# A change to a kernel

A Trainium2 kernel in Tile. Each change is traced through the code before it is run; then its result is given, and at the end why.

## The inputs

From the reference program:

~~~python
D_MODEL = 1024
BATCH = 1
SEQ = 1024
DEPTH = 1
DEC_BATCH = 1
DEC_SEQ = 64
PAST_LEN = 128
CHUNK = 64
EPS = 1e-6
ROPE_THETA = 10000.0
N_HEADS_A = 8
N_KV_A = 2
GROUP_A = N_HEADS_A // N_KV_A
HD_A = 64
D_ATT_A = N_HEADS_A * HD_A
D_KV_A = N_KV_A * HD_A
N_IDX_HEADS = 8
D_IDX = 32
D_QIDX = N_IDX_HEADS * D_IDX
IDX_SCALE = (N_IDX_HEADS * D_IDX) ** -0.5
TOPK_MAX = 256
Q_BLOCK = 128
POOL_WINDOWS = (2, 4, 8, 16)
N_POOL_GROUPS = 4
POOL_GROUP = 128
D_POOL = N_POOL_GROUPS * POOL_GROUP
POOL_HIST = 15
N_MEM = 256
N_HEADS_M = 4
HD_M = 128
D_MEM_ATT = N_HEADS_M * HD_M
N_BRANCH = 3
D_FF = -(-(8 * D_MODEL) // (3 * 256)) * 256
IN_WIDTHS = (D_ATT_A, D_KV_A, D_KV_A, D_QIDX, D_IDX, N_IDX_HEADS, D_POOL, D_MEM_ATT, N_BRANCH * D_MODEL)
D_IN = D_ATT_A + 2 * D_KV_A + D_QIDX + D_IDX + N_IDX_HEADS + D_POOL + D_MEM_ATT + N_BRANCH * D_MODEL
kernel_name = 'hybrid_dsa_pool_memory_streaming_step'
_drawn_inputs = setup_inputs
def setup_inputs(seed: int = 0) -> dict:
    key = jax.random.key(seed)
    ks = jax.random.split(key, 32)
    f32 = jnp.float32
    L = DEPTH
    def nrm(k, shape, scale):
        return jax.random.normal(k, shape, f32) * scale
    def gain(k, shape):
        return 1.0 + 0.1 * jax.random.normal(k, shape, f32)
    return {
        'x_prompt': nrm(ks[0], (BATCH, SEQ, D_MODEL), 1.0),
        'x_sample': nrm(ks[1], (DEC_BATCH, DEC_SEQ, D_MODEL), 1.0),
        'mem_prompt': nrm(ks[2], (BATCH, N_MEM, D_MODEL), 1.0),
        'cache_a_k': nrm(ks[3], (L, DEC_BATCH, PAST_LEN, N_KV_A, HD_A), 1.0),
        'cache_a_v': nrm(ks[4], (L, DEC_BATCH, PAST_LEN, N_KV_A, HD_A), 1.0),
        'cache_idx_k': nrm(ks[5], (L, DEC_BATCH, PAST_LEN, D_IDX), 1.0),
        'cache_pool': nrm(ks[6], (L, DEC_BATCH, POOL_HIST, D_POOL), 1.0),
        'cache_mem_k': nrm(ks[7], (L, DEC_BATCH, N_MEM, N_HEADS_M, HD_M), 1.0),
        'cache_mem_v': nrm(ks[8], (L, DEC_BATCH, N_MEM, N_HEADS_M, HD_M), 1.0),
        'g_mix': gain(ks[9], (L, D_MODEL)),
        'w_in': nrm(ks[10], (L, D_MODEL, D_IN), D_MODEL ** -0.5),
        'g_qa': gain(ks[11], (L, HD_A)),
        'g_ka': gain(ks[12], (L, HD_A)),
        'g_kidx': gain(ks[13], (L, D_IDX)),
        'g_qm': gain(ks[14], (L, HD_M)),
        'g_mem': gain(ks[15], (L, D_MODEL)),
        'w_mem_kv': nrm(ks[16], (L, D_MODEL, 2 * D_MEM_ATT), D_MODEL ** -0.5),
        'g_km': gain(ks[17], (L, HD_M)),
        'w_pool': nrm(ks[18], (L, N_POOL_GROUPS, POOL_GROUP, POOL_GROUP), POOL_GROUP ** -0.5),
        's_pool': gain(ks[19], (L, D_POOL)),
        'w_oa': nrm(ks[20], (L, D_ATT_A, D_MODEL), D_ATT_A ** -0.5),
        'w_ob': nrm(ks[21], (L, D_POOL, D_MODEL), D_POOL ** -0.5),
        'w_om': nrm(ks[22], (L, D_MEM_ATT, D_MODEL), D_MEM_ATT ** -0.5),
        'w_out': nrm(ks[23], (L, D_MODEL, D_MODEL), D_MODEL ** -0.5),
        'g_ffn': gain(ks[24], (L, D_MODEL)),
        'w_gate': nrm(ks[25], (L, D_MODEL, D_FF), D_MODEL ** -0.5),
        'w_up': nrm(ks[26], (L, D_MODEL, D_FF), D_MODEL ** -0.5),
        'w_down': nrm(ks[27], (L, D_FF, D_MODEL), D_FF ** -0.5),
    }
def setup_inputs(seed=0):
    import zlib
    import numpy as np
    out = dict(_drawn_inputs(seed))
    spreads = {}
    factors = {'g_qa': 4.926, 'g_qm': 8.0}
    for name, (base, spread) in spreads.items():
        noise = np.random.default_rng([zlib.crc32(name.encode()), seed]).standard_normal(out[name].shape)
        drawn = base * np.exp(spread * noise) if base else spread * noise
        out[name] = jnp.asarray(drawn.astype(out[name].dtype))
    for name, factor in factors.items():
        out[name] = (out[name] * factor).astype(out[name].dtype)
    return out
~~~

## The kernel

This version passes the check below. Parts that the changes do not touch are left out, as marked.

~~~python
from contextlib import ExitStack, nullcontext
import concourse.bass as bass
import concourse.tile as tile
from concourse import mybir
from concourse._compat import with_exitstack
from concourse.masks import make_identity
F32 = mybir.dt.float32
F32R = mybir.dt.float32r
AF = mybir.ActivationFunctionType
OP = mybir.AluOpType
AX = mybir.AxisListType
PSUM = bass.MemoryType.PSUM
DRAM = bass.MemoryType.DRAM
D = 1024
KT = D // 128
# ... lines 16 to 18 left out
T = SEQ + DEC
NB = 9
TS = [(b * 128, min(128, T - b * 128)) for b in range(NB)]
CH = [(0, 364), (364, 362), (726, 362)]
FCH = [(0, 256), (256, 256), (512, 256), (768, 320)]
OCH = [(0, 384), (384, 384), (768, 320)]
SETS = [(0, 512), (512, 576)]
ACH = [(0, 384), (384, 352), (736, 352)]
# ... lines 27 to 42 left out
def encoder_step(ctx: ExitStack, tc: tile.TileContext, a: dict, o: list):
    nc = tc.nc
    V, A, G, PE, SP = nc.vector, nc.scalar, nc.gpsimd, nc.tensor, nc.sync
    const = ctx.enter_context(tc.tile_pool(name="const", bufs=1))
    wp = ctx.enter_context(tc.tile_pool(name="wp", bufs=1))
    wl = ctx.enter_context(tc.tile_pool(name="wl", bufs=1))
    dram = ctx.enter_context(tc.tile_pool(name="dram", bufs=1, space=DRAM))
# ... lines 50 to 62 left out
        SP.dma_start(dst, bass.AP(tensor=src.tensor, offset=src.offset + off, ap=[[0, 128], [1, n]]))
# ... lines 64 to 73 left out
        return V.tensor_tensor(lo, src, hi.bitcast(F32), op=OP.subtract)
# ... lines 75 to 82 left out
    def split_tiles():
        return [wl.tile([128, 1024], F32R, name=nm, tag=nm, bufs=2) for nm in ("whi", "wlo")]
    def wblock(src, shape, raw=None, hl_=None):
        n = 1
        for s in shape:
            n *= s
        letters = "abc"[:len(shape)]
        pat = f"p ({' '.join(letters)}) -> p {' '.join(letters)}"
        kw = {l: s for l, s in zip(letters, shape)}
        raw = (raw_tile() if raw is None else raw)[:, :n]
        hi, lo = [t[:, :n] for t in (hl_ or split_tiles())]
        if src is not None:
            SP.dma_start(raw.rearrange(pat, **kw), src)
        round_hi(hi, raw)
        lo_of(lo, raw, hi)
        return hi.rearrange(pat, **kw), lo.rearrange(pat, **kw)
    def matmul3(ps, pairs, low_last=False):
        prods = [[(lh, rh), (lh, rl), (ll, rh)] for lh, ll, rh, rl in pairs]
        if low_last:
            prods = [[q for p in prods for q in p[:2]], [p[2] for p in prods]]
        prods = [q for p in prods for q in p]
        for i, (l, r) in enumerate(prods):
            PE.matmul(ps, l, r, start=i == 0, stop=i == len(prods) - 1)
    def rstd(r, ss, inv):
        G.tensor_scalar(r, ss, inv, EPS, op0=OP.mult, op1=OP.add)
        return G.tensor_tensor(r, r, mhalf[:r.shape[0], :r.shape[1]], op=OP.pow)
    def transpose_split(src, n, hi, lo):
# ... lines 110 to 116 left out
        return h_.ins, l_.ins, t_.ins
# ... lines 118 to 125 left out
    def rope(pool, out, src, n, heads, hd, C, S):
# ... lines 127 to 133 left out
        V.tensor_tensor(out, t1, t2, op=OP.add)
    def token_major(w, b, n_out):
        t0, n = TS[b]
        ps = mm()[:n, :n_out]
        matmul3(ps, [(hh[:, k, t0:t0 + n], hl[:, k, t0:t0 + n], w[0][:, k], w[1][k]) for k in range(KT)])
        return ps
    def tm_weights(pool, src, n, given=None):
# ... lines 141 to 146 left out
        for k0 in range(0, KT, step):
            k1 = min(KT, k0 + step)
            raw = wp.tile([128, 1024], F32, name="raw", tag="raw", bufs=3)[:, :(k1 - k0) * n]
            raw = raw.rearrange("p (k j) -> p k j", j=n)
            SP.dma_start(raw, src[:, k0:k1])
            round_hi(hi[:, k0:k1], raw)
            if given:
                lo_of(lo[k0 // step], raw, hi[:, k0:k1])
            else:
                lo_of(lo_all[:, k0:k1], raw, hi[:, k0:k1])
# ... lines 157 to 160 left out
        c = chunks_of(n)
        return ps.rearrange("p (c x) -> p c x", x=512)[:, :len(c), :c[0][1]]
    def as_view(t, n):
        return t.rearrange("p (c x) -> p c x", x=chunks_of(n)[0][1])
    side_m = dram.tile([KT, 2, 128, T], F32, name="side_m")
    side_a = dram.tile([KT, 2, 128, T], F32, name="side_a")
    gate_b = dram.tile([KT, 128, T], F32, name="gate_b")
    q_a = dram.tile([T, 512], F32, name="q_a")
    q_m = dram.tile([T, 512], F32, name="q_m")
    k_t = dram.tile([128, 2, 2, SEQ + PAST + DEC], F32, name="k_t")
# ... lines 171 to 177 stand in the diff
        return wp.tile([128, 1024], F32, name="raw", tag="raw", bufs=3)
    def head_norm(pool, ps, n, heads, hd, out):
        junk = pool.tile([128, 128], F32, name="hjunk", tag="hjunk", bufs=1)
        ss = pool.tile([128, heads], F32, name="hss", tag="hss", bufs=2)
        for h in range(heads):
            A.activation(junk[:n, :hd], ps[:, h * hd:(h + 1) * hd], AF.Square, accum_out=ss[:n, h:h + 1])
        r = pool.tile([128, heads], F32, name="hr", tag="hr", bufs=2)
        rstd(r[:n], ss[:n], 1.0 / hd)
        pv = ps.rearrange("p (h d) -> p h d", h=heads)
        V.tensor_tensor(out, pv, r[:n, :, None].to_broadcast([n, heads, hd]), op=OP.mult)
    def gate_block(w, xh_, xl_, ps, low_last=False):
# ... lines 189 to 197 left out
    def fraw():
        return fil.tile([128, 1024], F32, name="fraw", tag="fraw", bufs=1)
    def fgate(f):
        return wblock(a["w_gates"][f], (KT, 128), fraw())
    def fps(cn):
        return psum[0].tile([128, 512], F32, name="fl", tag="fl", bufs=n_fl[0])[:, :cn]
    def fsig(w, c0, cn, low_last=False):
        ps = fps(cn)
        gate_block(w, hh[:, :, c0:c0 + cn], hl[:, :, c0:c0 + cn], ps, low_last)
        sg = fil.tile([128, 384], F32, name="fsg", tag="fsg", bufs=FSG + FPT)[:, :cn]
        A.activation(sg, ps, AF.Tanh, scale=0.5)
# ... lines 209 to 212 left out
    with tc.tile_pool(name="xphase", bufs=1) as xp:
# ... lines 214 to 220 left out
        SP.dma_start(grow, bass.AP(tensor=a["g_mix"].tensor, offset=a["g_mix"].offset, ap=[[D, 1], [1, D]]))
        one_row = xp.tile([1, 128], F32, name="one_row")
        V.memset(one_row, 1.0)
        for c in (0, 512):
            ps = mm()
            gm_mm = PE.matmul(ps, one_row, grow[:, c:c + 512], start=True, stop=True).ins
            V.tensor_copy(gmix[:, c:c + 512], ps)
        with tc.issue_after(gm_mm):
            for _ in range(4):
                PE.matmul(spin, ident_r, wide_r, start=True, stop=True)
        for b in range(NB):
            t0, n = TS[b]
            xt = raw_tile() if b in (3, 4) else xp.tile([128, D], F32, name="xt", tag="xt", bufs=3)
            ldx.append(SP.dma_start(xt[:n], xrows(b)).ins)
            if b == 2:
                raws = [fraw(), raw_tile()]
                for f, raw in zip((8, 9), raws):
                    SP.dma_start(raw.rearrange("p (k j) -> p k j", k=KT), a["w_gates"][f])
                first.extend(split_tiles() for _ in raws)
                with tc.issue_after(sc_):
                    for (hi, lo), raw in zip(first, raws):
                        G.tensor_scalar(hi, raw, 1.0, 1.0, op0=OP.mult, op1=OP.mult)
            junk = xp.tile([128, D], F16, name="xjunk", tag="xjunk", bufs=1)
            ss = xp.tile([128, 1], F32, name="ss", tag="ss", bufs=3)
            with tc.issue_after(his[b - 2] if b < 5 else his[b - 3]) if b > 2 else nullcontext():
# ... lines 246 to 248 left out
            with tc.issue_after(wlo8) if b == 3 else tc.issue_after(lows[5 if b == 8 else b // 2 * 2 - 1]) if b > 1 else nullcontext():
                sc_ = V.scalar_tensor_tensor(xt[:n], xt[:n], r[:n], gmix[:n], op0=OP.mult, op1=OP.mult).ins
            if b in (2, 3):
                with tc.issue_after(sc_):
                    (hi, lo), raw = first[b - 2], raws[b - 2]
                    wlo8 = lo_of(lo, raw, hi).ins
            for l, k in zip((his, lows, trs), transpose_split(xt, n, hh[:, :, t0:t0 + n], hl[:, :, t0:t0 + n])):
                l.append(k)
            if b == 0:
                for _ in range(3):
                    PE.matmul(spin, ident_r, hh[:, 0:4, t0:t0 + n], start=True, stop=True)
    first[:] = [[t.rearrange("p (k j) -> p k j", k=KT) for t in w] for w in first]
    with tc.issue_after(ldx[-1]):
# ... lines 262 to 264 left out
    V.tensor_scalar(spool_c, spool_c, 0.5, None, op0=OP.mult)
    if True:
# ... lines 267 to 269 left out
        for k in (ldx[4], lows[7]):
            idx_c.enter_context(tc.issue_after(k))
# ... lines 272 to 287 left out
        with tc.issue_after(ldx[4]):
            SP.dma_start(ck, a["cache_idx_k"])
        ck_c = ExitStack()
        for k in (his[5], lows[5]):
            ck_c.enter_context(tc.issue_after(k))
# ... lines 293 to 328 left out
        def idx_scores(b, qt, wv):
# ... lines 330 to 332 left out
            for h in range(HI):
# ... lines 334 to 336 left out
                    PE.matmul(ps[:n, :cn], qt[:, h, :n], kstack[:, k0 + c:k0 + c + cn], start=True, stop=True)
                    A.activation(rl[:n, c:c + cn], ps[:n, :cn], AF.Relu)
                if h == 0:
                    V.tensor_scalar(score[b][:n], rl[:n, :nk], wv[:n, 0:1], None, op0=OP.mult)
                else:
                    s_ = V.scalar_tensor_tensor(score[b][:n], rl[:n, :nk], wv[:n, h:h + 1], score[b][:n],
                                                op0=OP.mult, op1=OP.add).ins
            return s_
        def prepare(i):
            raw = prep.tile([128, 1024], F32, name="praw", tag="praw", bufs=2)
# ... lines 347 to 353 stand in the diff
                SP.dma_start(w_pre[i, j], t.bitcast(F32))
        prep_c = tc.tile_pool(name="prep", bufs=1)
        prep = prep_c.__enter__()
        pj, tq = {}, {}
        for b in range(NB + 3):
            if b < NB:
                pj[b] = idx_proj(b)
            if 0 <= b - 1 < NB:
                tq[b - 1] = idx_trans(b - 1, *pj[b - 1])
# ... lines 363 to 369 stand in the diff
    with tc.tile_pool(name="mem", bufs=1) as mp:
        gmem = mp.tile([128, D], F32, name="gmem")
        bcast_row(gmem, a["g_mem"], 0, D)
        gkm = mp.tile([128, 128], F32, name="gkm")
        bcast_row(gkm, a["g_km"], 0, 128)
        mh = mp.tile([128, KT, 256], F32R, name="mh")
        ml = mp.tile([128, KT, 256], F32R, name="ml")
        for i in range(2):
            xt = raw_tile()
            SP.dma_start(xt, a["mem_prompt"][i * 128:(i + 1) * 128])
            h = row_norm(mp, xt, 128, gmem)
            transpose_split(h, 128, mh[:, :, i * 128:(i + 1) * 128], ml[:, :, i * 128:(i + 1) * 128])
        for c in range(4):
            w = tm_weights(mp, a["w_mem_kv"][c], 256)
            for i in range(2):
                ts = slice(i * 128, (i + 1) * 128)
                ps = mm()[:, :256]
                matmul3(ps, [(mh[:, k, ts], ml[:, k, ts], w[0][:, k], w[1][k]) for k in range(KT)])
# ... lines 388 to 390 left out
                if c < 2:
                    head_norm(mp, ps, 128, 2, 128, kv)
                    V.tensor_tensor(kv, kv, gkm[:, None, :].to_broadcast([128, 2, 128]), op=OP.mult)
                    SP.dma_start(o[6][ts, cs], kf)
                    SP.dma_start(mem_k[ts, cs], kf)
                else:
                    A.copy(kf, ps)
                    SP.dma_start(o[7][ts, cs], kf)
                    SP.dma_start(mem_v[ts, cs], kf)
    bp_c = tc.tile_pool(name="bmix", bufs=1)
    bp = bp_c.__enter__()
    bh = bp.tile([128, 4, T], F32R, name="bh")
    bl = bp.tile([128, 4, T], F32R, name="bl")
    if True:
# ... lines 405 to 413 left out
        if True:
# ... lines 415 to 430 left out
            def pooled(g, ph, pl):
                for c0, cn in CH:
                    c1 = c0 + cn
                    ps = mm()[:, :cn]
                    matmul3(ps, [(pwh[:, g], pwl[:, g], ph[:, c0:c1], pl[:, c0:c1])])
                    A.activation(bh[:, g, c0:c1], ps, AF.Copy, scale=spool_c[:, g:g + 1])
                    V.scalar_tensor_tensor(bl[:, g, c0:c1], ps, spool_c[:, g:g + 1], bh[:, g, c0:c1].bitcast(F32),
                                           op0=OP.mult, op1=OP.subtract)
            wait = []
            for g, win in enumerate(WINDOWS):
                wh, wlo = wblock(a["w_ub"][g], (KT, 128), None, ub_tiles())
# ... lines 442 to 444 left out
                for c0, cn in CH:
# ... lines 446 to 451 left out
                if wait:
                    pooled(*wait.pop())
# ... lines 454 to 461 left out
                while step < win:
                    nxt = pp.tile([128, E_], F32, name="pw", tag="pw", bufs=2)
                    for d0 in range(0, E_, PIECE):
                        e0, e1 = max(d0, 2 * step - 1), min(d0 + PIECE, E_)
                        G.tensor_tensor(nxt[:, e0:e1], cur[:, e0:e1], cur[:, e0 - step:e1 - step], op=OP.add)
# ... lines 467 to 476 left out
                wait.append((g, ph, pl))
    with tc.tile_pool(name="qm", bufs=1) as tp:
        for half in range(2):
            given = (pp.tile([128, KT, 256], F32R, name="qmhi", tag="ub", bufs=1),
                     [pp.tile([128, E_], F32R, name="qmlo", tag="pw", bufs=2)[:, :1024].rearrange("p (k j) -> p k j", j=256)
                      for _ in range(2)])
            w = tm_weights(tp, a["w_qm"][half], 256, given)
            for b in range(NB):
                if half == 0 and b == 4:
                    pooled(*wait.pop())
# ... lines 487 to 493 left out
    with tc.tile_pool(name="qa", bufs=1) as qp:
# ... lines 495 to 548 left out
            vf = kr[:n, 2:].rearrange("p h d -> p (h d)")
            SP.dma_start(o[2][t0:t0 + n] if b < 8 else o[8], kf)
            SP.dma_start(o[3][t0:t0 + n] if b < 8 else o[9], vf)
            SP.dma_start(v_a[t0:t0 + n], vf)
            kd = key_split(kr[:n, :2], n)
            if last:
                keys_t(*last)
            last = (kd, n, t0 if b < 8 else SEQ + PAST)
        keys_t(*last)
    def fill_gate(base, dst, f0=0, f1=KT):
        for f in range(f0, f1):
# ... lines 560 to 570 stand in the diff
                ps = fps(cn)
# ... lines 572 to 596 stand in the diff
    for c0, cn in FCH:
        xh_, xl_ = hh[:, :, c0:c0 + cn], hl[:, :, c0:c0 + cn]
        pss = [fps(cn) for _ in first]
        for j, (s, x_) in enumerate(((0, xh_), (0, xl_), (1, xh_))):
            with tc.issue_after(trs[c0 // 128 + 3]) if j == 2 and c0 < 768 else nullcontext():
                for w, ps in zip(first, pss):
                    for k in range(KT):
                        PE.matmul(ps, w[s][:, k], x_[:, k], start=j == 0 and k == 0, stop=j == 2 and k == KT - 1)
        for f, ps in enumerate(pss):
# ... lines 606 to 611 stand in the diff
    MS = 128 ** -0.5
    if True:
        moh, mol = bh, bl
        gp_c = tc.tile_pool(name="gp", bufs=1)
        gp = gp_c.__enter__()
        with tc.tile_pool(name="matw", bufs=1) as mp:
            def mem_softmax(ps, n):
                pv = ps[:n].rearrange("p (h m) -> p h m", h=2)
                mx = mp.tile([128, 2], F32, name="mx", tag="mx", bufs=3)[:n]
                V.tensor_reduce(mx, pv, axis=AX.X, op=OP.max)
# ... lines 622 to 653 left out
            for half in range(2):
# ... lines 655 to 678 left out
                def values_of(t, ex, pp_):
# ... lines 680 to 696 left out
                    ts = slice((t - 1) * 128, (t + 1) * 128)
                    A.copy(moh[:, hs2, ts], pv)
                    lo_of(mol[:, hs2, ts], pv, moh[:, hs2, ts])
                def sample(t):
# ... lines 701 to 705 left out
                    if t == 2:
# ... lines 707 to 709 left out
                        sm_.append(qs)
                    if t == 4:
# ... lines 712 to 715 left out
                        sm_.append(mem_softmax(lg, 64))
                    if t == 6:
# ... lines 718 to 720 left out
                        sm_.append(pT)
# ... lines 722 to 739 left out
    rest = [(f, ci) for f in range(KT) for ci in (1, 0)]
    fill_gate(0, side_a[:, 0], 0, 8)
    for _ in range(1):
        fill_om(*rest.pop(0))
    kv_c = tc.tile_pool(name="kvp", bufs=1)
    kT = kv_c.__enter__().tile([128, 2, 2, SEQ + PAST + DEC], F32R, name="kT")
    def load_keys(c0, c1):
        SP.dma_start(kT[:, :, :, c0:c1].bitcast(F32), k_t[:, :, :, c0:c1])
# ... lines 748 to 759 left out
        ps = mm(F32R)
# ... lines 761 to 766 left out
    def select(tag, tiles, on_act):
        ns = len(tiles)
        def small(name, dt=F32):
            return hpool.tile([128, ns], dt, name=f"{name}_{tag}")
# ... lines 771 to 775 left out
        cols = [(j, b, TS[b][1], nkey[b], 256 if b < 8 else 48) for j, b in enumerate(tiles)]
# ... lines 777 to 787 left out
        def count(bias, scale=None):
            for j, b, n, nk, k in cols:
                sc = score[b][:n]
                bj = 0.0 if bias is None else bias[:n, j:j + 1]
                sj = ssum[:n, j:j + 1]
                if on_act:
                    A.activation(junk[:n, :nk], sc, AF.Sign, bias=bj,
                                 scale=1.0 if scale is None else scale[:n, j:j + 1], accum_out=sj)
                else:
                    V.tensor_scalar(junk[:n, :nk], sc, bj, None, op0=OP.is_ge, op1=OP.add, accum_out=sj)
# ... lines 798 to 800 left out
        V.tensor_tensor(sgn, ssum, cut0, op=OP.is_ge)
        V.tensor_scalar(sgn, sgn, 2.0, -1.0, op0=OP.mult, op1=OP.add)
        V.tensor_tensor(cuta, sgn, cuta, op=OP.mult)
        V.tensor_tensor(cuta, cuta, cutb, op=OP.add)
# ... lines 805 to 812 left out
        if on_act:
# ... lines 814 to 816 left out
            V.tensor_scalar(cand, cand, 1, None, op0=OP.add)
# ... lines 818 to 820 left out
            V.tensor_tensor(shi, shi, hit, op=OP.add)
            V.scalar_tensor_tensor(cand, shi, 16, cand, op0=OP.logical_shift_left, op1=OP.bitwise_or)
            for j, b, n, nk, k in cols:
                V.tensor_scalar(snk[:, j:j + 1], cuta[:, j:j + 1], 0.5, (1 + nk) / 2.0, op0=OP.mult, op1=OP.add)
                signed(b, n, j)
                V.tensor_scalar(junk[:n, :nk], score[b][:n], cand[:n, j:j + 1].bitcast(F32), None,
                                op0=OP.is_ge, op1=OP.add, accum_out=ssum[:n, j:j + 1])
# ... lines 828 to 830 left out
        V.tensor_tensor(thr, tbit.bitcast(F32), sgn, op=OP.mult)
        V.memset(rank, 0.0)
        for j, b, n, nk, k in cols:
# ... lines 834 to 839 left out
            V.tensor_tensor(s, s, above, op=OP.add)
        for bit in range(10, -1, -1):
            if on_act:
                V.tensor_scalar(step, rank, -1.0, 0.5 - 2.0 ** bit, op0=OP.mult, op1=OP.add)
            else:
                V.tensor_scalar(step, rank, 2.0 ** bit, None, op0=OP.add)
            count(step)
            V.tensor_tensor(got, ssum, cut0, op=OP.is_ge)
            V.scalar_tensor_tensor(rank, got, 2.0 ** bit, rank, op0=OP.mult, op1=OP.add)
# ... lines 849 to 862 left out
    aoh, aol = bh, bl
    ORDER = (0, 2, 1, 3)
    HELD = (0, 1, 2, 6, 7, 8)
    a_held = []
    with tc.tile_pool(name="att", bufs=1, side="right") as ap_:
        def wide(name):
            return ap_.tile([128, 1024], F32, name=name, tag="pr", bufs=11)
        vf = [wide("vf").rearrange("p (b c) -> p b c", c=128) for _ in range(2)]
# ... lines 871 to 879 left out
        def queries_t(b):
# ... lines 881 to 885 left out
            if b == BLOCKS[1]:
                with tc.issue_after(ld.ins):
                    load_keys(384, 768)
                    load_keys(768, SEQ + PAST + DEC)
            qs = ap_.tile([128, HA, 2, HDA], F32R, name="qs", tag="qs", bufs=1)
            split_queries(qs, q, n, G)
            ps = tr(F32R)
            for h in range(HA):
                PE.transpose(ps[:, h * 128:h * 128 + n], qs[:n, h].rearrange("p s d -> p (s d)"), ident_r[:n, :n])
            qT = ap_.tile([128, HA, 128], F32R, name="qT", tag="qT", bufs=2)
            A.copy(qT[:, :, :n], ps.rearrange("p (h t) -> p h t", h=HA)[:, :, :n])
            return qT
        def softmax(b, kv, qT):
# ... lines 899 to 904 stand in the diff
                    if nk > 512:
                        lg = tr()
                    elif g in (0, 1):
                        lp = tr()
                        lg = lp[:, :512]
                    else:
                        lg = lp[:, 512:]
                    for i, (c, cn) in enumerate(chunks_of(nk)):
                        for s in range(2):
# ... lines 914 to 919 stand in the diff
                        share = 2 if nk > 256 else 4
                        if len(probs) % share == 0:
                            packed = wide("pr").rearrange("p (h t) -> p h t", h=share)
                        pr = packed[:n, len(probs) % share, :nk]
                    mx = ap_.tile([128, 1], F32, name="mx", tag="mx", bufs=4)[:n]
                    V.tensor_tensor_reduce(as_view(pr, nk), bank_view(lg, nk)[:n], as_view(score[b][:n], nk),
                                           scale=1.0, scalar=3.4e38, op0=OP.add, op1=OP.min, accum_out=mx)
                    A.activation(pr, pr, AF.Exp, bias=mx, scale=-1.0, accum_out=sm[:, len(probs):len(probs) + 1])
                    probs.append(pr)
                V.reciprocal(sm, sm)
                for j, pr in enumerate(probs):
                    G.tensor_scalar(pr, pr, sm[:, j:j + 1], 0.5, op0=OP.mult, op1=OP.mult)
                return probs
        def values(b, kv, probs):
# ... lines 934 to 936 left out
            if True:
                acc = psum[0].tile([128, 512], F32, name="acc", tag="acc", bufs=1)[:, :4 * n]
                nj = len(blocks)
                steps.clear()
                for ji, (c, cn, vi) in enumerate(blocks):
                    pt = mm() if rest or ji % 3 != 2 else fps(512)
                    for i in range(4):
                        t_ = PE.transpose(pt[:cn, i * n:(i + 1) * n], probs[i][:, c:c + cn], ident[:n, :n])
                    steps.append(t_.ins)
# ... lines 946 to 950 left out
                    for i, r in enumerate((ph, pl)):
                        m_ = PE.matmul(acc, vv, r, start=ji == 0 and i == 0, stop=ji == nj - 1 and i == 1)
                    steps.append(m_.ins)
# ... lines 954 to 958 left out
                av = held_of(b, cs) if b in HELD else ot
                V.tensor_tensor(av[0:64], acc[0:64, 0], ot[0:64], op=OP.add)
                V.tensor_tensor(av[64:128], acc[64:128, 1], ot[64:128], op=OP.add)
                if b not in HELD:
                    halves_of(av, cs, t0, n, V if b == BLOCKS[-1] else G)
        def held_of(b, cs):
            h0 = 128 * HELD.index(b)
            return a_held[0][:, cs, h0:h0 + TS[b][1]]
        def halves_of(av, cs, t0, n, eng):
            A.copy(aoh[:, cs, t0:t0 + n], av)
            eng.tensor_tensor(aol[:, cs, t0:t0 + n], av, aoh[:, cs, t0:t0 + n].bitcast(F32), op=OP.subtract)
# ... lines 970 to 979 stand in the diff
                probs = softmax(b, kv, qT)
                if not todo:
                    split_values()
                elif not a_held:
# ... lines 984 to 996 stand in the diff
    def merge(f, c0, cn, gt, pin, ps, after=None):
        c1 = c0 + cn
        if f % 2 == 0 and (f, c0) in FIRST:
            oa_w[f // 2] = prepared(4 + f // 2)
        ow = oa_w[f // 2]
        with tc.issue_after(after) if after else nullcontext():
            matmul3(ps, [(ow[0][:, f % 2, k], ow[1][:, f % 2, k], aoh[:, k, c0:c1], aol[:, k, c0:c1]) for k in range(4)])
        V.scalar_tensor_tensor(gt, gt, 1.0, ps, op0=OP.add, op1=OP.mult)
        V.tensor_tensor(pin, pin, gt, op=OP.add)
    oa_w, early_pin = {}, []
    FIRST = [(f, 0) for f in range(0, KT, 2)]
    for f in range(4):
        gt, pin = merge_bufs(side_a, f, 0, ACH[0][1])
        merge(f, *ACH[0], gt, pin, tr()[:, :ACH[0][1]], (None, last_lm[0], steps[2], steps[-1])[f])
        early_pin.append(pin)
# ... lines 1012 to 1020 left out
    y_d = dram.tile([KT, 128, T], F32, name="y_d")
    mix_c, mixed = [], []
    for i in (1, 0):
# ... lines 1024 to 1027 left out
        mix_c.append(tc.tile_pool(name=f"mix{i}", bufs=1, side="right"))
# ... lines 1029 to 1038 left out
    def keep_mixed(f, c0, cn, pin):
        for i, (t0, n) in enumerate(SETS):
            b0, b1 = max(c0, t0), min(c0 + cn, t0 + n)
            if b0 < b1:
                part, d = pin[:, b0 - c0:b1 - c0], slice(b0 - t0, b1 - t0)
# ... lines 1044 to 1046 left out
    for f in range(KT):
        sides = row.tile([128, 2, T - W1], F32, name="side", tag="side", bufs=3)
        ld = SP.dma_start(sides, side_a[f, :, :, W1:].rearrange("s p t -> p s t")).ins
        if f < len(early_pin):
            keep_mixed(f, *ACH[0], early_pin[f])
        else:
            gt, pin = merge_bufs(side_a, f, *ACH[0])
            merge(f, *ACH[0], gt, pin, mm()[:, :W1])
            keep_mixed(f, *ACH[0], pin)
        for c0, cn in ACH[1:]:
            gt, pin = sides[:, 0, c0 - W1:c0 - W1 + cn], sides[:, 1, c0 - W1:c0 - W1 + cn]
            merge(f, c0, cn, gt, pin, mm()[:, :cn])
            keep_mixed(f, c0, cn, pin)
        if f >= 4:
            with tc.issue_after(ld):
# ... lines 1062 to 1071 left out
    wlo_d = dram.tile([KT, 128, 1024], F32, name="wlo_d")
    w_ld = []
    def out_weights(i, f):
        raw = raw_tile()
        hi, lo = split_tiles()
        w_ld[:] = [SP.dma_start(raw.rearrange("p (k j) -> p k j", k=KT), a["w_out"][f]).ins]
        if i == 0:
            round_hi(hi, raw)
            lo_of(lo, raw, hi)
            SP.dma_start(wlo_d[f], lo.bitcast(F32))
        else:
            SP.dma_start(lo.bitcast(F32), wlo_d[f])
            round_hi(hi, raw)
        return [t.rearrange("p (k j) -> p k j", k=KT) for t in (hi, lo)]
    def out_proj(i, between={}):
# ... lines 1087 to 1090 left out
        for f in range(KT):
            wo = ahead.pop()
            if f + 1 < KT:
                ahead.append(out_weights(i, f + 1))
            if i == 0:
                with tc.issue_after(ld), tc.issue_after(w_ld[0]):
# ... lines 1097 to 1099 left out
            for c0, cn in ([(t0, n)] if n <= 512 else halves(i)):
                c1, d0, d1 = c0 + cn, c0 - t0, c0 - t0 + cn
                ps = mm()[:, :cn]
                gate_block(wo, mixed[i][0][:, :, d0:d1], mixed[i][1][:, :, d0:d1], ps)
                V.tensor_tensor(y[:, f, d0:d1], ps, y[:, f, d0:d1], op=OP.add)
                SP.dma_start(y_d[f, :, c0:c1], y[:, f, d0:d1])
                if f == 0:
                    A.activation(sq[:, d0:d1], y[:, f, d0:d1], AF.Square)
                else:
                    s2 = y0p.tile([128, 576], F32, name="s2", tag="s2", bufs=1)[:, d0:d1]
                    A.activation(s2, y[:, f, d0:d1], AF.Square)
                    G.tensor_tensor(sq[:, d0:d1], sq[:, d0:d1], s2, op=OP.add)
        return sq
    def norm_stat(i, sq):
# ... lines 1114 to 1116 left out
        for j, s in enumerate(starts):
            PE.matmul(pc[:, j:j + 1], sq[:, s:s + 128], ones[:, :1], start=True, stop=True)
        r = yp.tile([128, 5], F32, name="rn", tag="rn", bufs=2)[:, :len(starts)]
        V.tensor_scalar(r, pc[:, :len(starts)], 1.0 / D, EPS, op0=OP.mult, op1=OP.add)
        G.tensor_tensor(r, r, mhalf[:, :len(starts)], op=OP.pow)
        dgs = [yp.tile([128, 128], F32, name="dg", tag="dg", bufs=5) for s in starts]
        for j, dg in enumerate(dgs):
            V.tensor_scalar(dg, ident, r[:, j:j + 1], None, op0=OP.mult)
        return dgs, starts
    def norm_rows(i, dgs, starts):
        n = SETS[i][1]
        rb = yp.tile([128, 576], F32, name="rb", tag="rb", bufs=1)
        for c0 in range(0, n, 512):
# ... lines 1130 to 1135 left out
            c1 = min(c0 + 512, n)
            A.copy(rb[:, c0:c1], ps[:, :c1 - c0])
# ... lines 1138 to 1160 left out
    def pair_product(name, p, sets, outs, finish, loaded=None):
        raws = []
        for e in range(2):
            raw = raw_tile() if name == "w_up" else fa.tile([128, 1024], F32, name="fr", tag="fr", bufs=2)
            ld = SP.dma_start(raw.rearrange("p (k j) -> p k j", k=KT), a[name][p + e * NP])
            raws.append(raw)
        if loaded:
            loaded(ld.ins)
# ... lines 1169 to 1174 left out
        def product(dst, w, q, start, stop, then):
            if turn2[0] % 2 == 0:
                pair_w[:] = split_tiles()
# ... lines 1178 to 1198 left out
        def add(t, ps):
            return lambda i: V.tensor_tensor(t[i], ps[i], t[i], op=OP.add)
        product(chain, a11, 0, True, False, lambda i: A.copy(t11[i], chain[i]))
        s1 = wsum(V if len(sets) > 1 else G, a21, OP.add, a22)
# ... lines 1203 to 1206 left out
        product(side, s4, 2, False, True, add(t12, side))
        s3 = wsum(G, a11, OP.subtract, a21)
        product(chain, s3, 6, False, False, add(t22, chain))
        product(one, a12, 1, True, True, add(t11, one))
        product(chain, a22, 3, False, True, lambda i: finish(i, t21[i], chain[i]))
    def keep_u(i, p, u, t):
        c0, c1 = UC[i], UC[i + 1]
# ... lines 1214 to 1216 left out
        def store():
            SP.dma_start(u_d[p][0, :, c0:c1], b11)
            SP.dma_start(u_d[p][1:3, :, c0:c1].rearrange("q p t -> p q t"), u[:, 1])
            SP.dma_start(u_d[p][3:7, :, c0:c1].rearrange("q p t -> p q t"), t)
        return store
    def down_load(p):
        pool, tag, n = ((dn, "ud", T), (b12_p, "b12", 1024))[p % 2 == 0]
        rs = [pool.tile([128, n], F32, name="dr", tag=tag, bufs=2)[:, :1024] for e in range(2)]
        for e, r in enumerate(rs):
            SP.dma_start(r.rearrange("p (f j) -> p f j", f=KT), a["w_down"][2 * p + e])
        return rs
    def down_sums(r0, r1):
        a11, a21, a12, a22 = r0[:, :512], r0[:, 512:], r1[:, :512], r1[:, 512:]
        V.tensor_tensor(a11, a11, a21, op=OP.subtract)
        V.tensor_tensor(a21, a21, a22, op=OP.add)
        V.tensor_tensor(a22, a22, a11, op=OP.subtract)
        V.tensor_tensor(a12, a12, a22, op=OP.subtract)
    def down_store(p, rs):
        for e, r in enumerate(rs):
            SP.dma_start(s_d[p][e], r)
    def direct(p, between={}):
        n = SETS[0][1]
        h = n // 2
        blocks = [[(HH[0][0][q], HH[0][1][q]) if q is not None else b12_hl for q in qs] for qs in ((0, 1), (None, 2))]
        g = fu.tile([128, 2, n], F32, name="tg", tag="tg", bufs=2)
        for name in ("w_gate", "w_up"):
            for e in range(2):
                w = ahead.pop()
                if nxt:
                    ahead.append(wblock(nxt.pop(0), (KT, 128)))
# ... lines 1247 to 1259 left out
    def hidden(p, sets):
# ... lines 1261 to 1269 left out
        def sums_loads(ins):
            with tc.issue_after(ins):
                got.extend((s, down_load(s)) for s in SUMS_AT.get(p, ()))
        def stores(ins):
            for f in later:
                f()
            if p == NP - 1:
                sums_loads(ins)
        pair_product("w_gate", p, sets, g, gate_last, stores)
        later.clear()
# ... lines 1280 to 1284 left out
        sums_of.clear()
        v = {i: out(i, "tu", 1) for i in sets}
        def up_last(i, t, ps):
# ... lines 1288 to 1291 left out
            later.append(keep_u(i, p, gi, vi.rearrange("p e c t -> p (e c) t")))
        pair_product("w_up", p, sets, v, up_last, sums_loads if p < NP - 1 else None)
        if p < NP - 1:
            for s, rs in got:
                down_sums(*rs)
            sums_of.extend(got)
# ... lines 1298 to 1305 left out
    UC = (0, SETS[0][1] // 2, T // 2)
    u_d = [dram.tile([7, 128, T // 2], F32, name=f"u{p}") for p in range(NP)]
    s_d = [dram.tile([2, 128, 1024], F32, name=f"s{p}") for p in range(NP)]
# ... lines 1309 to 1317 left out
    def first_sums(k, rb):
        sums = [fa.tile([128, 512], F32, name="ws", tag="ws", bufs=4) for _ in range(2)]
        block_sums(0, k, rb, HH[0], [t[:, e * 256:e * 256 + 256] for t in sums for e in range(2)], b12_hl)
    def first_rows():
        rb0.append(norm_rows(0, *st.pop()))
        first_sums(0, *rb0)
    st, rb0 = [], []
    sq1 = out_proj(1, {1: lambda: st.append(norm_stat(0, sq0)), 2: first_rows, 3: lambda: first_sums(1, *rb0),
                       4: lambda: first_sums(2, *rb0), 5: lambda: first_sums(3, *rb0)})
    st.append(norm_stat(1, sq1))
# ... lines 1328 to 1330 left out
    HH.append(combos(hp1_c.__enter__(), 1))
# ... lines 1332 to 1337 left out
    ahead = [wblock(nxt.pop(0), (KT, 128))]
    rbs = []
    direct(0, {("w_gate", 1): lambda: rbs.append(norm_rows(1, *st.pop())),
# ... lines 1341 to 1353 left out
    def down_block(q, p):
        early = late is None
        if early:
            raw, uf = raw_tile()[:, :512], fa.tile([128, 1024], F32, name="fr", tag="fr", bufs=2)[:, :T // 2]
            wh, wlo = [t[:, :512] for t in split_tiles()]
            ud = dn.tile([128, T], F32R, name="ud", tag="ud", bufs=2)
            uh, ul = ud[:, :T // 2], ud[:, T // 2:]
        else:
            raw = late.tile([128, 512], F32, name="raw2", tag="raw2", bufs=8)
# ... lines 1363 to 1365 left out
        last_ld[:] = [SP.dma_start(uf, u_d[p][q]).ins]
        if q in (0, 1, 3):
            f0 = 4 if q == 3 else 0
            SP.dma_start(raw.rearrange("p (f j) -> p f j", f=4), a["w_down"][2 * p + (q > 0)][:, f0:f0 + 4])
        else:
            e, h = {6: (0, 0), 4: (0, 1), 2: (1, 0), 5: (1, 1)}[q]
            SP.dma_start(raw, s_d[p][e, :, h * 512:h * 512 + 512])
        A.copy(wh, raw)
        lo_of(wlo, raw, wh)
# ... lines 1375 to 1377 left out
    def down_mm(acc, ops, f, i, start, stop):
        wh, wlo, uh, ul = ops
        fs, cs = slice(f * 128, f * 128 + 128), slice(UC[i], UC[i + 1])
        for j, (l, r) in enumerate(((wh, uh), (wh, ul), (wlo, uh))):
# ... lines 1382 to 1385 left out
    for q, first_, last_, fh, c, done in ((4, True, False, 1, 1, False), (2, False, True, 0, 1, False), (1, True, True, 0, 0, False),
# ... lines 1387 to 1390 left out
        def evict(f, i):
            s0 = SETS[i][0] + c * (SETS[i][1] // 2)
            y = yl[:, 4 * fh + f, s0:s0 + SETS[i][1] // 2]
            V.tensor_tensor(y, acc[f, i], y, op=OP.add)
# ... lines 1395 to 1398 left out
        for p in range(NP):
# ... lines 1400 to 1407 left out
            if q == 4 and p == 5:
                with tc.issue_after(last_ld[0]):
                    for f in later:
                        f()
            if q in Y_AT:
                for f, i in FI[max(0, 2 * p - 12 if q == 4 and p < 9 else p - 3):max(0, 2 * p - 10 if q == 4 and p < 9 else p - 2)]:
                    f, c0 = f + 4 * Y_AT[q][0], SETS[i][0] + Y_AT[q][1] * (SETS[i][1] // 2)
                    with tc.issue_after(last_ld[0]):
# ... lines 1416 to 1419 left out
            else:
                held.append(ops)
        for f, i in FI:
            for j, ops in enumerate(held):
# ... lines 1424 to 1427 left out
_OUTS = [(1, 1024, 1024), (1, 64, 1024), (1, 1, 1024, 2, 64), (1, 1, 1024, 2, 64), (1, 1, 1024, 32), (1, 1, 15, 512),
# ... lines 1429 to 1437 left out
def kernel(**inputs):
# ... lines 1439 to 1447 left out
    for g, win in enumerate(WINDOWS):
# ... lines 1449 to 1452 left out
    arr = {
# ... lines 1454 to 1462 left out
        "w_oa": cols(x["w_oa"][0], 128), "w_ob": cols(x["w_ob"][0], 128), "w_om": cols(x["w_om"][0], 128),
# ... lines 1464 to 1479 left out
    outs = [nc.dram_tensor(f"out_{i}_dram", s, F32, kind="ExternalOutput").ap() if s else None for i, s in enumerate(_FLAT)]
# ... lines 1481 to 1484 left out
    rest = tuple(np.asarray(r.results[0][f"out_{i}_dram"]).reshape(s) for i, s in enumerate(_OUTS) if i > 1)
    return (y_all[:SEQ].reshape(_OUTS[0]), y_all[SEQ:].reshape(_OUTS[1])) + rest
~~~

## The check

Each version is built for the chip and then run in the instruction-level simulator with its race detector on. The run must end, and the outputs must be finite and agree with the reference within bounds. A version can fail by a data race, a semaphore race, a deadlock, NaN or inf, wrong values, a read of memory that it has not written, or a refusal by the build. The simulator fills memory that was never written with NaN and refuses most reads of bytes that still belong to an earlier tile. Tile gives a tile its slot at its first write; tiles of one tag take their slots in the order in which the code first writes them, while other ready work may be reordered; a deadlock over slots is found when the kernel is built.

## Change 1, to the kernel above

~~~diff
--- before.py
+++ after.py
@@ -171,7 +171,8 @@
     v_a = dram.tile([T, 128], F32, name="v_a")
     mem_k = dram.tile([256, 512], F32, name="mem_k")
     mem_v = dram.tile([256, 512], F32, name="mem_v")
-    w_pre = dram.tile([KT, 2, 128, 1024], F32, name="w_pre")
+    w_pre = dram.tile([12, 2, 128, 1024], F32, name="w_pre")
+    ob_x = dram.tile([128, 8, OCH[2][1]], F32, name="ob_x")
     def xrows(b):
         return a["x_prompt"][b * 128:(b + 1) * 128] if b < 8 else a["x_sample"]
     def raw_tile():
@@ -347,7 +348,7 @@
             hi, lo = [prep.tile([128, 1024], F32R, name=nm, tag=nm, bufs=1) for nm in ("phi", "plo")]
             f = i % 4 * 2
             SP.dma_start(raw.rearrange("p (f k j) -> p f k j", f=2, k=4),
-                         a["w_om" if i < 4 else "w_oa"][f:f + 2].rearrange("f p k j -> p f k j"))
+                         a[("w_om", "w_oa", "w_ob")[i // 4]][f:f + 2].rearrange("f p k j -> p f k j"))
             G.tensor_scalar(hi, raw, 1.0, 1.0, op0=OP.mult, op1=OP.mult)
             lo_of(lo, raw, hi)
             for j, t in enumerate((hi, lo)):
@@ -363,7 +364,7 @@
             if 0 <= b - 2 < NB and tq[b - 2]:
                 last_sc = idx_scores(b - 2, *tq[b - 2])
                 with tc.issue_after(last_sc):
-                    for i in ((b - 4,) if b < 10 else (6, 7)):
+                    for i in ((b + 4,), (2 * b - 12, 2 * b - 11))[b > 5]:
                         prepare(i)
         prep_c.__exit__(None, None, None)
     ip_c.__exit__(None, None, None)
@@ -560,11 +561,16 @@
             w = fgate(base + f)
             for c0, cn in CH:
                 SP.dma_start(dst[f, :, c0:c0 + cn], fsig(w, c0, cn))
+    def prepared(i):
+        ts = split_tiles()
+        for j, t in enumerate(ts):
+            SP.dma_start(t.bitcast(F32), w_pre[i, j])
+        return [t.rearrange("p (f k j) -> p f k j", f=2, k=4) for t in ts]
     def fill_ob():
         for f in range(KT):
             if f % 2 == 0:
-                ow = wblock(a["w_ob"][f:f + 2].rearrange("f p k j -> p f k j"), (2, 4, 128), fraw())
-            for c0, cn in CH:
+                ow = prepared(8 + f // 2)
+            for c0, cn in OCH[:2]:
                 c1 = c0 + cn
                 pt = fil.tile([128, 384], F32, name="fpt", tag="fsg", bufs=FSG + FPT)[:, :cn]
                 SP.dma_start(pt, gate_b[f, :, c0:c1])
@@ -572,25 +578,41 @@
                 matmul3(ps, [(ow[0][:, f % 2, k], ow[1][:, f % 2, k], bh[:, k, c0:c1], bl[:, k, c0:c1]) for k in range(4)])
                 V.scalar_tensor_tensor(pt, pt, 1.0, ps, op0=OP.add, op1=OP.mult)
                 SP.dma_start(side_m[f, 1, :, c0:c1], pt)
-    def prepared(i):
-        ts = split_tiles()
-        for j, t in enumerate(ts):
-            SP.dma_start(t.bitcast(F32), w_pre[i, j])
-        return [t.rearrange("p (f k j) -> p f k j", f=2, k=4) for t in ts]
     om_w = {}
     def merge_bufs(src, f, c0, c1):
         t = gp.tile([128, 2, 384], F32, name="gt", tag="gt", bufs=4)[:, :, :c1 - c0]
         SP.dma_start(t, src[f, :, :, c0:c1].rearrange("s p t -> p s t"))
         return t[:, 0], t[:, 1]
-    def fill_om(f, ci, other=False):
+    ob_t, late_m = [], {}
+    def ob_late(f, after):
+        c0, cn = OCH[2]
+        if not ob_t:
+            ob_t.extend(wp.tile([128, 1024], F32R, name="obx", tag="raw", bufs=3) for _ in range(3))
+            for i, t in enumerate(ob_t):
+                n = min(3, 8 - 3 * i)
+                SP.dma_start(t[:, :n * cn].rearrange("p (s t) -> p s t", s=n).bitcast(F32), ob_x[:, 3 * i:3 * i + n])
+        if f % 2 == 0:
+            om_w["b"] = prepared(8 + f // 2)
+        t = gp.tile([128, 2, 384], F32, name="gt", tag="gt", bufs=4)[:, :, :cn]
+        SP.dma_start(t[:, 0], side_m[f, 0, :, c0:c0 + cn])
+        SP.dma_start(t[:, 1], gate_b[f, :, c0:c0 + cn])
+        late_m[f] = t
+        x = [ob_t[j // 3][:, j % 3 * cn:j % 3 * cn + cn] for j in range(8)]
+        with tc.issue_after(after):
+            ps = fps(cn)
+            matmul3(ps, [(om_w["b"][0][:, f % 2, k], om_w["b"][1][:, f % 2, k], x[k], x[4 + k]) for k in range(4)])
+        V.scalar_tensor_tensor(t[:, 1], t[:, 1], 1.0, ps, op0=OP.add, op1=OP.mult)
+    def fill_om(f, ci, other=False, after=None):
         if (f // 2, ci == 2) not in om_w:
             om_w[f // 2, ci == 2] = prepared(f // 2)
         ow = om_w[f // 2, ci == 2]
         c0, cn = OCH[ci]
         c1 = c0 + cn
-        gt, pin = merge_bufs(side_m, f, c0, c1)
+        t = late_m.get(f)
+        gt, pin = merge_bufs(side_m, f, c0, c1) if t is None else (t[:, 0], t[:, 1])
         ps = mm()[:, :cn] if other else fps(cn)
-        matmul3(ps, [(ow[0][:, f % 2, k], ow[1][:, f % 2, k], bh[:, k, c0:c1], bl[:, k, c0:c1]) for k in range(4)])
+        with tc.issue_after(after) if after else nullcontext():
+            matmul3(ps, [(ow[0][:, f % 2, k], ow[1][:, f % 2, k], bh[:, k, c0:c1], bl[:, k, c0:c1]) for k in range(4)])
         V.scalar_tensor_tensor(gt, gt, 1.0, ps, op0=OP.add, op1=OP.mult)
         G.tensor_tensor(pin, pin, gt, op=OP.add)
         SP.dma_start(side_a[f, 1, :, c0:c1], pin)
@@ -606,6 +628,8 @@
             sg = fil.tile([128, 384], F32, name="fsg", tag="fsg", bufs=FSG + FPT)[:, :cn]
             A.activation(sg, ps, AF.Tanh, scale=0.5)
             SP.dma_start(gate_b[f, :, c0:c0 + cn], sg)
+    for j, t in enumerate((bh, bl)):
+        SP.dma_start(ob_x[:, 4 * j:4 * j + 4], t[:, :, OCH[2][0]:].bitcast(F32))
     fill_gate(8, gate_b, 2, 8)
     fill_gate(16, side_m[:, 0], 0, 8)
     fill_ob()
@@ -899,6 +923,7 @@
             n, nk, k0 = TS[b][1], nkey[b], 0 if b < 8 else SEQ
             if True:
                 probs = []
+                logits.clear()
                 sm = ap_.tile([128, 4], F32, name="sm", tag="sm", bufs=4)[:n]
                 for g in ORDER:
                     h = kv * 4 + g
@@ -914,6 +939,7 @@
                             lm = PE.matmul(lg[:n, i * 512:i * 512 + cn], qT[:, h, :n], kT[:, kv, s, k0 + c:k0 + c + cn],
                                            start=s == 0, stop=s == 1)
                     last_lm[:] = [lm.ins]
+                    logits.append(lm.ins)
                     if nk > 512:
                         pr = wide("pr")[:n, :nk]
                     else:
@@ -970,10 +996,16 @@
         def release(bs):
             for b in bs:
                 halves_of(held_of(b, slice(0, 4)), slice(0, 4), *TS[b], G)
-        todo, steps, last_lm = None, [], []
+        todo, steps, last_lm, logits = None, [], [], []
         for i in range(3):
             fill_om(*rest.pop(0), other=i % 3 > 0)
-        late_fills = [2, 2, 1, 1, 1, 1]
+        late_fills = [3, 3, 3, 3, 2, 2]
+        def fill(after):
+            e = rest.pop(0)
+            if len(e) > 1:
+                fill_om(*e, after=after)
+            else:
+                ob_late(*e, after)
         for b in BLOCKS:
             qT = queries_t(b)
             for kv in range(2):
@@ -984,13 +1016,16 @@
                     early_c.__exit__(None, None, None)
                     held_c = tc.tile_pool(name="held", bufs=1)
                     a_held.append(held_c.__enter__().tile([128, 4, 128 * len(HELD) - 64], F32, name="a_held"))
-                for _ in range(1 if b in HELD else late_fills.pop(0)):
-                    fill_om(*rest.pop(0))
+                if b in HELD:
+                    fill(None)
                 if todo:
                     values(*todo)
+                if b not in HELD:
+                    for i in range(late_fills.pop(0)):
+                        fill(logits[i])
                 if not rest and b in HELD:
                     release(HELD[:3])
-                    rest = [(f, 2) for f in range(KT)]
+                    rest = [e for f in range(0, KT, 2) for e in ((f,), (f + 1,), (f, 2), (f + 1, 2))]
                 todo = (b, kv, probs)
         values(*todo)
         release(HELD[3:])
~~~

### Trace

1. The diff, hunk by hunk.
 - `w_pre` grows from 8 to 12 leading entries. A new DRAM tile `ob_x` is [128, 8, 320].
 - `prepare` picks its source by `("w_om", "w_oa", "w_ob")[i // 4]`.
 - The call loop changes which `i` is prepared at each `b`.
 - `prepared` moves above `fill_ob`. `fill_ob` takes `prepared(8 + f // 2)` (tags `whi`, `wlo`) instead of `wblock(..., fraw())`, and walks `OCH[:2]` instead of `CH`.
 - `ob_late` is new: tag `raw` (three tiles), tag `gt`, `ob_x`, `side_m`, `gate_b`, a `fps` bank. `fill_om` gains `after` and uses `late_m`.
 - `bh` and `bl` columns 768 to 1088 are stored to `ob_x`.
 - `softmax` records `logits`. The attention loop changes its fill counts and the entries of `rest`.

2. `prepare` source and shapes. For i = 8..11, `i // 4` is 2, so the source is `w_ob`, and `f = i % 4 * 2` gives 0, 2, 4, 6. The host builds `w_ob` with the same `cols(..., 128)` call as `w_om`, so the slice has the same shape. The engines and operands are unchanged. This place is sound.

3. Which indices are prepared? The loop is `for b in range(NB + 3)`, so b = 0..11, and the guard is `0 <= b - 2 < NB and tq[b - 2]`, so b is at most 10.
 - In the old text, b = 4..9 gave `b - 4` = 0..5 and b = 10 gave 6, 7. All eight entries were needed, so `tq` is non-empty for b = 4..10. At b = 2 and 3 the old index would have been negative, which suggests an empty `tq`; the result below does not need it.
 - In the new text, `((b + 4,), (2 * b - 12, 2 * b - 11))[b > 5]`:
 b = 4 gives 8; b = 5 gives 9; b = 6 gives 0, 1; b = 7 gives 2, 3; b = 8 gives 4, 5; b = 9 gives 6, 7; b = 10 gives 8, 9.
 - If b = 2 or 3 did pass the guard, they would give 6 and 7.
 There are twelve calls at b = 4..10, but entries 8 and 9 are made twice. The largest index for b up to 5 is 9, and the largest for b up to 10 is 20 - 11 = 9. Indices 10 and 11 are reached by no trip.

4. Does anything else write `w_pre[10]` or `w_pre[11]`? The only printed writer is `SP.dma_start(w_pre[i, j], t.bitcast(F32))` inside `prepare`. `prepare` allocates from `prep`, which is opened after its definition and closed by `prep_c.__exit__` straight after this loop. The lines between are all printed, and the loop holds the only call. So no other call can fill them.

5. Who reads them? In `fill_ob`, `if f % 2 == 0: ow = prepared(8 + f // 2)`:
 f = 0 reads `w_pre[8]`, f = 2 reads `w_pre[9]`, f = 4 reads `w_pre[10]`, f = 6 reads `w_pre[11]`.
 `prepared` runs `SP.dma_start(t.bitcast(F32), w_pre[i, j])` for j = 0, 1. At f = 4 both 128 x 1024 halves come from DRAM that no instruction has written. `fill_ob()` is called unconditionally, before attention. No order of ready work supplies the missing writer.

6. What follows from those bytes? `matmul3` uses `ow[0]` and `ow[1]` for f = 4 to 7, `V.scalar_tensor_tensor(pt, ...)` combines the result with the gate, and `side_m[f, 1]` takes it. `fill_om` then adds it into `pin` and stores it to `side_a`. With never-written memory holding NaN, the bytes of the unwritten read are NaN. `ob_late` repeats the read for f = 4 and f = 6.

7. Double writing of entries 8 and 9: the second write stores the same values, and `w_pre` is one Tile tile whose accesses are tracked. That is wasted work and no fault.

8. `OCH[:2]` in `fill_ob` covers 0 to 768. A 384-wide piece fits the [128, 384] `fsg` tile, and `fps` gives 512 fp32, one bank, within the one-bank limit that the Trainium skill's PSUM page states for a matmul output. The remaining 320 columns are left to `ob_late`, whose `c0, cn = OCH[2]` is 768, 320. The cover is complete.

9. `ob_x` layout. The store puts `bh` in rows 0..3 and `bl` in 4..7. The loads take n = 3, 3, 2 rows, 960 columns at most of 1024. `x[j]` is tile `j // 3`, offset `j % 3 * 320`: row 5 is tile 1, offset 640, correct. The pairs `x[k]`, `x[4 + k]` are high and low. The store is traced before `moh, mol = bh, bl` are overwritten, and Tile orders that overwrite behind the store's read.

10. Can the three `obx` tiles starve tag `raw`? They take all three slots at their first writes. The printed attention code, `prepared` included, takes no `raw` tile while `ob_late` still needs them, so the next `raw_tile` users, such as `out_weights`, come after the last reads. No cycle shows in the printed lines; the left-out ones are not judged.

11. `gt` and the split tiles. The entries run (0,), (1,), (0, 2), (1, 2), (2,), and so on. Two `gt` tiles are live out of four, and each of `whi` and `wlo` holds one ob and one om tile out of two. The later `prepared` comes after the earlier pair's last use in code order.

12. Counts. `rest` holds 16, less 1, less 3, so 12; six `HELD` blocks with two `kv` each pop 12. The refill is 4 x 4 = 16, and `late_fills` sums to 3+3+3+3+2+2 = 16. `logits[i]` goes to index 2 of four recorded matmuls. `fill` separates (f,) from (f, 2) by length. `ob_late(f)` precedes `fill_om(f, 2)`, so `late_m[f]` exists.

13. Weighing. The rest of the rewrite is consistent. The one certain fault, on every schedule, is that `w_pre[10]` and `w_pre[11]` are read and never written, first at f = 4 of `fill_ob`. It is forecast to fail as a read of never-written memory; NaN on the way is the same fault's next sign, and nothing printed precedes it.

Verdict before the run: it reads memory that it has not written, or goes out of bounds (chance of passing: 3 in 100).

### Result

The version produced NaN or inf.

~~~text
NonfiniteError: w_pre_89 has 131072 nan elements, 100%
~~~

## Trying a fix

Step 3 found it, with steps 4 and 5: `w_pre[10]` and `w_pre[11]` have no writer. The message's `w_pre_89` is that tensor, and 131072 is 128 x 1024, one half read by `prepared(10)` or `prepared(11)`. The trips b = 4 and 5 must supply them.

~~~diff
--- before.py
+++ after.py
@@ -365,5 +365,5 @@
                 last_sc = idx_scores(b - 2, *tq[b - 2])
                 with tc.issue_after(last_sc):
-                    for i in ((b + 4,), (2 * b - 12, 2 * b - 11))[b > 5]:
+                    for i in ((b + 6,), (2 * b - 12, 2 * b - 11))[b > 5]:
                         prepare(i)
         prep_c.__exit__(None, None, None)
~~~

b = 4 and 5 now prepare 10 and 11, and b = 6 to 10 prepare 0 to 9, so each of the twelve entries is written once before `fill_ob`. The number of calls and their tiles stay as they were. The remaining risk is a fault that the NaN hid, in the `issue_after(logits[i])` ordering or in slots of `raw`, `gt` and the split tiles around `ob_late`; the printed counts show none. Chance of passing: 90 in 100.

The patched version passed the check.

The pass confirms that `(b + 6,)` cures the fault: with 10 and 11 written on the trips b = 4 and 5, each of the twelve entries has a writer, and no order is added. It gives up nothing of the change. The try's "must" is too strong: with `b + 4` kept for b = 4 and 5, the trip b = 10 could have prepared 10 and 11 instead. Its "written once" also rests on `tq` being empty for b = 2 and 3, which left-out lines decide; if those trips passed the guard, `b + 6` would only write 8 and 9 a second time. The pass settles the `raw`, `gt` and `issue_after` doubts for the check only; the patched version was not run on a chip.

## Why change 1 failed

The rule that decides the case is that a block of DRAM scratch must be written before it is read; it comes from the code and the check's NaN fill. Before the change `fill_ob` did not depend on `w_pre` at all: it split `w_ob` itself through `wblock`, and `b - 4` with `(6, 7)` covered all eight entries that the other readers used.

A chip would be harmed too (not run): the second half of `w_ob` never reaches `w_pre`, so leftover DRAM bytes would serve as weights.

The trace in hindsight. The forecast was right about the cause; steps 3 to 5 decided it, and their indices recount correctly. One phrase is off: step 13's "forecast to fail as a read of never-written memory" against the reported `NonfiniteError`. The unwritten read is the event, and the checker names it by its NaN, which step 13 had put second.

Step 12's counts, 12 and 16, recount, but that the `HELD` blocks empty `rest` at the right point rests on `BLOCKS`, which is left out. Step 10 leaves lines unjudged, and says so. The patched version keeps the `obx`, `gt` and `late_fills` code unchanged, so its pass covers them as well.

To carry over. When a change enlarges a scratch buffer and rewrites the index formula that fills it, list every index written over all trips and every index read; a right number of calls can still repeat some entries and miss others.
